# A change to a kernel

A Trainium2 kernel in Tile for eight cores. Each change is traced through the code before it is run; then its result is given, and at the end why.

## The inputs

From the reference program:

~~~python
D_MODEL = 1024
BATCH = 1
SEQ = 2048
DEPTH = 1
CTX_LEN = 256
GRID_W = 64
ROPE_THETA = 10000.0
Q_BLOCK = 128
LN_EPS = 1e-5
RMS_EPS = 1e-6
SUBLN_EPS = 1e-5
MLA_HEADS = 8
MLA_NOPE = 64
MLA_ROPE = 32
MLA_V = 64
MLA_Q_LORA = 384
MLA_KV_LORA = 256
MLA_WIDTH = MLA_HEADS * MLA_V
MLA_SCALE = (MLA_NOPE + MLA_ROPE) ** -0.5
DIFF_HEADS = 4
DIFF_HD = 64
DIFF_WIDTH = DIFF_HEADS * 2 * DIFF_HD
DIFF_SCALE = DIFF_HD ** -0.5
IN_SPLITS = (
    MLA_Q_LORA,
    MLA_KV_LORA,
    MLA_ROPE,
    MLA_WIDTH,
    DIFF_WIDTH,
    DIFF_WIDTH,
    DIFF_WIDTH,
    DIFF_WIDTH,
    2 * D_MODEL,
)
N_IN = sum(IN_SPLITS)
IN_OFFSETS = tuple(int(o) for o in np.cumsum(IN_SPLITS)[:-1])
ALPHA = (2 * DEPTH) ** 0.25
BETA = (8 * DEPTH) ** -0.25
kernel_name = "hybrid_mla_diffattn_dit_layer"
_drawn_inputs = setup_float32
def setup_float32(seed: int = 0) -> dict:
    key = jax.random.key(0)
    ks = jax.random.split(key, 20)
    nrm = lambda k, shape, s: jax.random.normal(k, shape, jnp.float32) * s
    L, D = DEPTH, D_MODEL
    return {
        "x": nrm(ks[0], (BATCH, SEQ, D), 1.0),
        "c": nrm(ks[1], (BATCH, D), 1.0),
        "ctx": nrm(ks[2], (BATCH, CTX_LEN, D), 1.0),
        "c_ctx": nrm(ks[3], (D,), 1.0),
        "w_mod": nrm(ks[4], (L, D, 3 * D), 0.5 * D ** -0.5),
        "b_mod": nrm(ks[5], (L, 3 * D), 0.01),
        "w_in": nrm(ks[6], (L, D, N_IN), D ** -0.5),
        "mla_q_norm": 1.0 + nrm(ks[7], (L, MLA_Q_LORA), 0.01),
        "mla_kv_norm": 1.0 + nrm(ks[8], (L, MLA_KV_LORA), 0.01),
        "w_uq": nrm(ks[9], (L, MLA_Q_LORA, MLA_HEADS * (MLA_NOPE + MLA_ROPE)), MLA_Q_LORA ** -0.5),
        "w_ukv": nrm(ks[10], (L, MLA_KV_LORA, MLA_HEADS * (MLA_NOPE + MLA_V)), MLA_KV_LORA ** -0.5),
        "diff_lambda": nrm(ks[11], (L, 4, DIFF_HD), 0.1),
        "diff_subln": 1.0 + nrm(ks[12], (L, 2 * DIFF_HD), 0.01),
        "w_oa": nrm(ks[13], (L, MLA_WIDTH, D), BETA * MLA_WIDTH ** -0.5),
        "w_ob": nrm(ks[14], (L, DIFF_WIDTH, D), BETA * DIFF_WIDTH ** -0.5),
        "w_out": nrm(ks[15], (L, D, D), BETA * D ** -0.5),
        "ln_g": 1.0 + nrm(ks[16], (L, D), 0.01),
        "ln_b": nrm(ks[17], (L, D), 0.01),
    }
def setup_float32(seed=0):
    import zlib
    import numpy as np
    out = dict(_drawn_inputs(seed))
    spreads = {}
    factors = {'ctx': 8.0,
     'c_ctx': 8.0,
     'b_mod': 8.0,
     'mla_q_norm': 8.0,
     'mla_kv_norm': 8.0,
     'w_uq': 8.0,
     'w_ukv': 6.794,
     'diff_lambda': 8.0,
     'diff_subln': 64.0,
     'w_oa': 6.748,
     'ln_g': 31.871,
     'ln_b': 32.84,
     'w_ob': 3.148}
    for name, (base, spread) in spreads.items():
        noise = np.random.default_rng([zlib.crc32(name.encode()), seed]).standard_normal(out[name].shape)
        drawn = base * np.exp(spread * noise) if base else spread * noise
        out[name] = __import__('jax').numpy.asarray(drawn.astype(out[name].dtype))
    for name, factor in factors.items():
        out[name] = (out[name] * factor).astype(out[name].dtype)
    return out
def setup_inputs():
    return {k: jnp.asarray(v).astype(jnp.bfloat16) for k, v in setup_float32(0).items()}
~~~

## The kernel

This version passes the check below. Parts that the changes do not touch are left out, as marked.

~~~python
import numpy as np
from contextlib import ExitStack
from concourse import mybir
import concourse.bass as bass
from concourse.kernels.custom_comms.mesh import tile_mesh_allgather_device, tile_mesh_alltoall_device
F32 = mybir.dt.float32
R32 = mybir.dt.float32r
BF = mybir.dt.bfloat16
ACT = mybir.ActivationFunctionType
ALU = mybir.AluOpType
AX = mybir.AxisListType
ALL = ("core_a", "core_b", "hbm")
GROUPS = [list(range(8))]
MLA_SCALE = 96.0 ** -0.5
DIFF_SCALE = 64.0 ** -0.5
ALPHA = 2.0 ** 0.25
def input_shard_spec():
    return {
        "x": (None, ALL, None),
        "w_mod": (None, None, ALL),
        "b_mod": (None, ALL),
    }
def _rope_rows(d_dim, half, tok):
    inv = 10000.0 ** (-np.arange(half, dtype=np.float64) / half)
    pos = [tok // 64, tok % 64]
    ang = np.zeros((d_dim, len(tok)))
    for d in range(d_dim):
        ang[d] = pos[d // (2 * half)] * inv[d % half]
    return np.cos(ang), np.sin(ang)
def _rope_perm(d_dim, half):
    p = np.zeros((d_dim, d_dim))
    for d in range(d_dim):
        if d % (2 * half) < half:
            p[d + half, d] = -1.0
        else:
            p[d - half, d] = 1.0
    return p
def kernel(tc, ins, outs):
# ... lines 39 to 43 left out
    for r in range(8):
# ... lines 45 to 47 left out
        td.append(np.tile(np.stack([cd, sd], 1)[:, :, None, :], (2, 1, 2, 1)))
        tq.append(np.tile(np.stack([cq_, sq_], 1), (4, 1, 1)))
# ... lines 50 to 55 left out
    cst_d = nc.inline_tensor(cst.astype(bf16), name="cst_d")
    w_in = ins["w_in"][0].rearrange("(k p) n -> p k n", p=128)
    E = mybir.EngineType
    with ExitStack() as st:
        per = st.enter_context(tc.sbuf_pool(name="per", bufs=1, side="left"))
        wgp = st.enter_context(tc.sbuf_pool(name="wgp", bufs=3, side="left"))
        wk = st.enter_context(tc.sbuf_pool(name="wk", bufs=2, side="left"))
        PE_ = tc.sbuf_pool(name="pe", bufs=1, side="right")
        pe = PE_.__enter__()
        WS = tc.sbuf_pool(name="wsm", bufs=3, side="right")
        wsm = WS.__enter__()
        PA = tc.sbuf_pool(name="pa", bufs=1, side="right")
        pa_ = PA.__enter__()
        PG = tc.psum_pool(name="psg0", bufs=8)
        psg0 = PG.__enter__()
        gen_pool = [psg0]
        st.enter_context(tc.manual_schedule(engines={E.PE, E.DVE, E.Activation, E.Pool, E.SP}))
        U = lambda f, *a: (lambda: f(*a))
        def gen(shape, dtype=F32, name="g"):
            return gen_pool[0].tile(shape, dtype, name=name, tag="g")
        def aux(shape, dtype=F32, name="x"):
            return psx.tile(shape, dtype, name=name, tag="x")
        def wtile(n, name="wg"):
            return wgp.tile([128, 8, n], BF, name=name, tag="wg")
        def stile(shape, name):
            return wsm.tile(shape, BF, name=name, tag="ws")
        def hold(t, src):
            nc.vector.tensor_copy(t, src)
        cin = per.tile([128, 2, 8], BF, name="cin")
        nc.sync.dma_start(out=cin[:, 0, :], in_=ins["c"][0].rearrange("(p k) -> p k", k=8))
        nc.sync.dma_start(out=cin[:, 1, :], in_=ins["c_ctx"].rearrange("(p k) -> p k", k=8))
        bm = per.tile([1, 384], BF, name="bm")
        nc.sync.dma_start(out=bm[:], in_=ins["b_mod"][0:1, :])
        wm = stile([128, 8, 384], "wm")
        nc.scalar.dma_start(out=wm[:], in_=ins["w_mod"][0].rearrange("(p k) n -> p k n", k=8))
        xo = per.tile([128, 2, 1024], BF, name="xo")
        nc.sync.dma_start(out=xo[:], in_=ins["x"][0].rearrange("(i p) d -> p i d", p=128))
        cstb = per.tile([128, 3, 128], BF, name="cstb")
        nc.sync.dma_start(out=cstb[:], in_=cst_d[:, :, :])
        idb, prd = cstb[:, 0, :], cstb[:, 1, :]
        co = pa_.tile([128, 2, 1024], BF, name="co")
        nc.sync.dma_start(out=co[:], in_=ins["ctx"][0].rearrange("(i p) d -> p i d", p=128))
        QTd = per.tile([128, 2176], BF, name="QTd")
        KTd = per.tile([128, 2304], BF, name="KTd")
        Vd = per.tile([128, 18, 129], BF, name="Vd")
        QT = per.tile([128, 2048], R32, name="QT")
        KT = per.tile([128, 2304], R32, name="KT")
        Vm = per.tile([128, 18, 65], BF, name="Vm")
        onf = pe.tile([128, 256], F32, name="onf")
        nc.gpsimd.memset(onf[:], 1.0)
        one4 = per.tile([1, 2, 2], BF, name="one4")
        nc.vector.memset(one4[:], 0.0)
        nc.vector.memset(one4[:, :, 0:1], 1.0)
        onesb = per.tile([128, 128], BF, name="onesb")
# ... lines 110 to 116 left out
        ones = pe.tile([128, 2], R32, name="ones")
        nc.vector.tensor_copy(ones[:], onf[:, 0:2])
        th = per.tile([128, 2, 8], F32, name="th")
        nc.scalar.activation(th[:], cin[:], ACT.Tanh, scale=0.5)
        s2 = per.tile([128, 2, 8], F32, name="s2")
        nc.vector.scalar_tensor_tensor(s2[:], th[:], 1.0, cin[:], op0=ALU.add, op1=ALU.mult)
        nc.vector.tensor_scalar(s2[:], s2[:], 0.5, None, op0=ALU.mult)
        sc = per.tile([128, 8, 2, 2], BF, name="sc")
        nc.vector.tensor_copy(sc[:, :, :, 0], s2[:].rearrange("p v k -> p k v"))
        nc.vector.tensor_tensor(sc[:, :, :, 1], s2[:].rearrange("p v k -> p k v"), sc[:, :, :, 0], op=ALU.subtract)
        for j in range(9):
            nc.scalar.copy(KT[96:128, j * 256:(j + 1) * 256], onf[96:128, :])
        for j in range(4):
            nc.scalar.activation(QT[96:128, j * 256:(j + 1) * 256], onf[96:128, :], ACT.Copy, scale=0.0)
        pm = gen([128, 3, 2, 2])
        for j in range(3):
            for k in range(8):
                nc.tensor.matmul(pm[:, j].rearrange("p v h -> p (v h)"), wm[:, k, j * 128:(j + 1) * 128], sc[:, k].rearrange("p v h -> p (v h)"), start=(k == 0), stop=False)
            nc.tensor.matmul(pm[:, j].rearrange("p v h -> p (v h)"), bm[0:1, j * 128:(j + 1) * 128], one4[:].rearrange("p v h -> p (v h)"), start=False, stop=True)
        m6 = per.tile([128, 3, 2], F32, name="m6")
        nc.vector.tensor_reduce(m6[:], pm[:], axis=AX.X, op=ALU.add)
        mod8 = per.tile([128, 8, 6], F32, name="mod8")
        tile_mesh_allgather_device(tc, mod8[:], m6[:].rearrange("p j v -> p (j v)"), "R p f -> S p R f", replica_groups=GROUPS)
        pid = nc.sync.partition_id()
        pid_act = nc.scalar.partition_id()
        src = m6[0:1, 0, 0:1]
        qnb = pe.tile([128, 5], BF, name="qnb")
        wc1 = stile([128, 8, 288], "wc1")
        wc2 = stile([128, 8, 384], "wc2")
        tabd = pe.tile([128, 2, 2, 256], BF, name="tabd")
        tabq = pe.tile([128, 2, 256], F32, name="tabq")
        wdk, wdq, wdv = wtile(512, "wdk"), wtile(512, "wdq"), wtile(512, "wdv")
        wukv = stile([128, 2, 8, 128], "wukv")
        wukvR = pe.tile([128, 2, 1024], R32, name="wukvR")
        wuqR = pe.tile([128, 3, 768], R32, name="wuqR")
        wcr = pe.tile([128, 2, 128], R32, name="wcr")
        for t in (wc1[0:1, 0, 0:1], qnb[0:1, 0:1], wc2[0:1, 0, 0:1], wdk[0:1, 0, 0:1], tabd[0:1, 0, 0, 0:1], wdq[0:1, 0, 0:1], tabq[0:1, 0, 0:1], wdv[0:1, 0, 0:1]):
            hold(t, src)
        nc.sync.dma_start(out=wc1[:], in_=w_in[:, :, 384:672])
        nc.sync.dma_start(out=qnb[:, 0:3], in_=ins["mla_q_norm"][0].rearrange("(k p) -> p k", p=128))
        nc.sync.dma_start(out=qnb[:, 3:5], in_=ins["mla_kv_norm"][0].rearrange("(k p) -> p k", p=128))
        nc.sync.dma_start(out=wc2[:], in_=w_in[:, :, 0:384])
        nc.sync.dma_start(out=wdk[:], in_=w_in[:, :, 1696:2208])
        nc.sync.dma_start(out=tabd[:], in_=tab_d[bass.ds(pid, 1)].rearrange("o d c b t -> (o d) c b t"))
        nc.sync.dma_start(out=wdq[:], in_=w_in[:, :, 1184:1696])
        nc.sync.dma_start(out=tabq[:], in_=tab_q[bass.ds(pid, 1)].rearrange("o d c t -> (o d) c t"))
        nc.sync.dma_start(out=wukv[:].rearrange("p k h n -> p k (h n)"), in_=ins["w_ukv"][0].rearrange("(k p) n -> p k n", p=128))
        wuq = stile([128, 3, 8, 96], "wuq")
        nc.sync.dma_start(out=wuq[:].rearrange("p k h n -> p k (h n)"), in_=ins["w_uq"][0].rearrange("(k p) n -> p k n", p=128))
        nc.sync.dma_start(out=wdv[:], in_=w_in[:, :, 2208:2720])
        idf = per.tile([128, 128], F32, name="idf")
        nc.vector.tensor_copy(idf[:], idb)
        idr = per.tile([128, 128], R32, name="idr")
        nc.vector.tensor_copy(idr[:], idb)
        prq = pe.tile([128, 128], R32, name="prq")
        nc.vector.tensor_copy(prq[:], cstb[:, 2, :])
        xT = pa_.tile([128, 2, 8, 128], BF, name="xT")
        cT = pa_.tile([128, 2, 8, 128], BF, name="cT")
# ... lines 175 to 180 left out
        for p in range(2):
            pt = gen([128, 8, 128], BF)
            for k in range(8):
                nc.tensor.transpose(pt[:, k, :], co[:, p, k * 128:(k + 1) * 128], idb)
            pts_c.append(pt)
        mod = per.tile([128, 24, 2], F32, name="mod")
        nc.vector.tensor_copy(mod[:].rearrange("p b v -> p (b v)"), mod8[:].rearrange("p r s -> p (r s)"))
        nc.vector.tensor_scalar(mod[:, 8:16, :], mod[:, 8:16, :], 1.0, None, op0=ALU.add)
        for p in range(2):
            nc.vector.tensor_copy(cT[:, p], pts_c[p][:])
        wcR = pa_.tile([128, 8, 672], R32, name="wcR")
        hr = pa_.tile([128, 8, 512], R32, name="hr")
        hball = per.tile([128, 8, 512], BF, name="hball")
# ... lines 194 to 203 left out
        craw = pa_.tile([128, 2, 512], F32, name="craw")
# ... lines 205 to 211 left out
        for t in range(2):
            csq = wk.tile([128, 512], R32, name="csq", tag="w1")
# ... lines 214 to 216 left out
        kraw = pa_.tile([128, 256], R32, name="kraw")
# ... lines 218 to 222 left out
        qn = pe.tile([128, 5], F32, name="qn")
        nc.vector.tensor_copy(qn[:], qnb[:])
        cqR = pe.tile([128, 3, 256], R32, name="cqR")
        csqq = []
        for t in range(3):
# ... lines 228 to 230 left out
            csq = wk.tile([128, 256], R32, name="csq", tag=("w2", "w2", "w3")[t])
# ... lines 232 to 242 left out
        ka = pa_.tile([128, 256], F32, name="ka")
        kb = pa_.tile([128, 256], F32, name="kb")
        krs = pe.tile([128, 256], R32, name="krs")
# ... lines 246 to 260 left out
        def rsqrt(*a):
            for f in rsqrt_steps(*a):
                f()
        sK = pe.tile([64, 8, 256], BF, name="sK")
        sQ = pe.tile([64, 8, 256], BF, name="sQ")
        sV = pe.tile([128, 8, 2, 129], BF, name="sV")
        sMV = pe.tile([128, 8, 2, 65], BF, name="sMV")
        nc.gpsimd.memset(sV[:, :, :, 128:129], 1.0)
        nc.gpsimd.memset(sMV[:, :, :, 64:65], 2.0)
        def qk_mm(w, jj):
            pq_ = gen([128, 2, 256])
            for b in range(2):
                j = 2 * jj + b
                for k in range(8):
                    nc.tensor.matmul(pq_[:, b, :], w[:, k, j * 128:(j + 1) * 128], hball[:, k, 256:512], start=(k == 0), stop=(k == 7))
            qk = wk.tile([128, 2, 256], BF, name="qk", tag="w1")
            nc.scalar.copy(qk[:], pq_[:])
            return qk, jj
        def qk_rope(st_, dst, between=()):
# ... lines 280 to 283 left out
            t1 = wk.tile([128, 2, 256], BF, name="t1", tag="w2")
            nc.vector.tensor_tensor(t1[:], qk[:], tabd[:, 0], op=ALU.mult)
            between[0]()
            t2 = wk.tile([128, 2, 256], BF, name="t2", tag="w3")
# ... lines 288 to 296 left out
        rc6 = pe.tile([128, 3, 6], F32, name="rc6")
# ... lines 298 to 307 left out
        for i in range(6):
            dg = pa_.tile([128, 128], F32, name=f"dgr{i}")
            nc.vector.tensor_scalar(dg[:], idf[:], rc6[:, 2, i:i + 1], None, op0=ALU.mult)
            dgs.append(dg)
        def v_mm(t):
            pv = gen([128, 4, 128])
            for k in range(8):
                nc.tensor.matmul(pv[:].rearrange("p a b -> p (a b)"), hball[:, k, 256 + t * 128:384 + t * 128], wdv[:, k, :], start=(k == 0), stop=(k == 7))
            nc.scalar.copy(sV[:, 0::2, t, 0:128], pv[:])
            nc.scalar.copy(sV[:, 1::2, t, 0:128], pv[:])
# ... lines 318 to 336 left out
        nc.scalar.copy(Vd[:, 0:2, 0:128], pv[:])
        def exchange(pairs):
            with tc.collective(replica_groups=GROUPS, shared_outs=[o for o, _ in pairs], sems=len(pairs)) as cc:
                for (o, i), sem in zip(pairs, cc.sems):
                    if len(i.shape) == 3:
                        cc.remote_dma_broadcast_einops(o, i, remote_sem=sem, rearrange="R p S f -> S p R f")
                    else:
                        cc.remote_dma_broadcast_einops(o, i, remote_sem=sem, repeat="R p f -> S p R f")
                for (o, _), sem in zip(pairs, cc.sems):
                    cc.wait_inc(sem, 16, acquire=[o])
        exchange([(KTd[0:64, 256:2304].rearrange("d (r i) -> d r i", r=8), sK[:]),
                  (QTd[0:64, 0:2048].rearrange("d (r i) -> d r i", r=8), sQ[:]),
                  (Vd[:, 2:18, :].rearrange("p (r t) d -> p r (t d)", r=8), sV[:].rearrange("p h t d -> p h (t d)"))])
        nc.vector.tensor_tensor(ka[96:128], kraw[96:128], tabq[96:128, 0, :], op=ALU.mult)
        nc.vector.tensor_tensor(kb[96:128], prot[96:128], tabq[96:128, 1, :], op=ALU.mult)
        nc.vector.tensor_tensor(krs[64:96], ka[96:128], kb[96:128], op=ALU.add)
        kax = per.tile([64, 1], F32, name="kax")
        kab = per.tile([64, 1], BF, name="kab")
        nc.vector.tensor_reduce(kax[:], KTd[0:64, 256:2304], axis=AX.X, op=ALU.max, apply_absolute_value=True)
        nc.vector.tensor_scalar(kab[:], kax[:], -1.01, None, op0=ALU.mult)
        def chunk(Q, rows, c):
            return Q[0:rows, 0:2048].rearrange("d (r p i) -> d p r i", r=8, p=2)[:, c // 2, 4 * (c % 2):4 * (c % 2) + 4, :]
        HD = dict(i=0, Q=QTd, K=KTd, mr=64, sr=128, V=Vd, dv=128, scale=DIFF_SCALE)
        HM = dict(i=1, Q=QT, K=KT, mr=96, sr=128, V=Vm, dv=64, scale=MLA_SCALE)
        nmax = per.tile([128, 2, 4, 4], R32, name="nmax")
        xmax = per.tile([128, 2, 5], F32, name="xmax")
        rcp = per.tile([128, 2, 1], F32, name="rcp")
        xmr = per.tile([128, 5], F32, name="xmr")
        nmr = per.tile([128, 4], F32, name="nmr")
        def max_piece(H, c, qt, g):
            nm, mx = nmax[:, H["i"], c], xmax[:, qt % 2]
            q0 = (4 * (c % 2) + qt) * 256 + (c // 2) * 128
            n = 512 if g < 4 else 256
            pm_ = gen([128, 512])
            nc.tensor.matmul(pm_[:, 0:n], H["Q"][0:H["mr"], q0:q0 + 128], H["K"][0:H["mr"], g * 512:g * 512 + n], start=True, stop=True)
            nc.vector.tensor_reduce(mx[:, g:g + 1], pm_[:, 0:n], axis=AX.X, op=ALU.max)
            if g == 4:
                nc.vector.tensor_reduce(nm[:, qt:qt + 1], mx, axis=AX.X, op=ALU.max, negate=True)
        def max_full(H, c):
            return [(0.26 if g < 4 else 0.13, U(max_piece, H, c, qt, g)) for qt in range(4) for g in range(5)] + [(0.3, U(max_end, H, c))]
        def max_bound(H, c):
            qa = wk.tile([64, 4, 128], BF, name="qa", tag="w2") if c == 0 else p2.tile([64, 4, 128], BF, name=f"qa{c}")
            fs["qa", c] = qa
            nc.vector.scalar_tensor_tensor(qa[:], chunk(H["Q"], 64, c), -1.0, chunk(H["Q"], 64, c), op0=ALU.mult, op1=ALU.max)
        def max_bound2(H, c):
            qa, pb = fs["qa", c], gen([128, 4])
            for qt in range(4):
                nc.tensor.matmul(pb[:, qt:qt + 1], qa[:, qt, :], kab[:], start=True, stop=True)
            nm = nmax[:, H["i"], c]
            nc.vector.scalar_tensor_tensor(nm, pb[:], 60.0 / DIFF_SCALE, nm, op0=ALU.add, op1=ALU.min)
        def max_ctx(H, c, u):
            pm_ = gen([128, 2, 256])
            for i in range(2):
                q0 = (4 * (c % 2) + 2 * u + i) * 256 + (c // 2) * 128
                nc.tensor.matmul(pm_[:, i, :], H["Q"][0:H["mr"], q0:q0 + 128], H["K"][0:H["mr"], 0:256], start=True, stop=True)
            nc.vector.tensor_reduce(nmax[:, H["i"], c, 2 * u:2 * u + 2], pm_[:], axis=AX.X, op=ALU.max, negate=True)
        def max_end(H, c):
            nm = nmax[:, H["i"], c]
            ptm = gen([1, 4, 128])
            for qt in range(4):
                nc.tensor.matmul(ptm[:, qt, :], nm[:, qt:qt + 1], idr[:], start=True, stop=True)
            r = H["mr"]
            nc.vector.tensor_copy(chunk(H["Q"], r + 1, c)[r:r + 1], ptm[:])
        fs = {}
        max_bound(HD, 0)
        max_ctx(HD, 0, 0)
# ... lines 403 to 409 left out
                nc.tensor.matmul(rqp[:, b, i * 128:(i + 1) * 128], onf[:, 0:128], dgs[4 + i][:], start=True, stop=True)
        rq = pe.tile([128, 2, 256], F32, name="rq")
        rkvs = wk.tile([128, 512], F32, name="rkvs", tag="w1")
        nc.scalar.copy(rkvs[:], rkv[:])
        nc.scalar.copy(rq[:], rqp[:])
        max_bound2(HD, 0)
        max_end(HD, 0)
        ckv = pe.tile([128, 2, 512], R32, name="ckv")
        for t in range(2):
            nc.vector.scalar_tensor_tensor(ckv[:, t, :], craw[:, t, :], qn[:, 3 + t:4 + t], rkvs[:], op0=ALU.mult, op1=ALU.mult)
        PA.__exit__(None, None, None)
        WS.__exit__(None, None, None)
        PG.__exit__(None, None, None)
        PS = tc.sbuf_pool(name="ps", bufs=1, side="right")
        ps_ = PS.__enter__()
        sMK = ps_.tile([64, 8, 256], R32, name="sMK")
        sMQ = ps_.tile([96, 8, 256], R32, name="sMQ")
        p2 = st.enter_context(tc.sbuf_pool(name="p2", bufs=1, side="left"))
        pp = st.enter_context(tc.sbuf_pool(name="pp", bufs=4, side="left"))
        pst = st.enter_context(tc.psum_pool(name="pst", bufs=3))
        psx = st.enter_context(tc.psum_pool(name="psx", bufs=1))
        psa = st.enter_context(tc.psum_pool(name="psa", bufs=2))
        psg = st.enter_context(tc.psum_pool(name="psg", bufs=2))
        gen_pool[0] = psg
        def mla_k(jj):
            pk = gen([128, 2, 256])
            for b in range(2):
                j = 2 * jj + b
                for k in range(2):
                    nc.tensor.matmul(pk[:, b, :], wukvR[:, k, j * 128:(j + 1) * 128], ckv[:, k, 256:512], start=(k == 0), stop=(k == 1))
            nc.scalar.copy(sMK[:, 4 * jj:4 * jj + 3:2, :], pk[0:64])
            nc.vector.tensor_copy(sMK[:, 4 * jj + 1:4 * jj + 4:2, :], pk[64:128])
        def mla_v(t):
            pv = gen([128, 8, 64])
            for k in range(2):
                nc.tensor.matmul(pv[:].rearrange("p a b -> p (a b)"), ckv[:, k, 256 + t * 128:384 + t * 128], wukvR[:, k, 512:1024], start=(k == 0), stop=(k == 1))
            nc.scalar.copy(sMV[:, :, t, 0:64], pv[:])
        def mla_kv_ctx():
            pkn = gen([128, 256])
            for k in range(2):
                nc.tensor.matmul(pkn[:], wcr[:, k, :], ckv[:, k, 0:256], start=(k == 0), stop=(k == 1))
            nc.scalar.copy(KT[0:64, 0:256], pkn[0:64, :])
            pvm = gen([128, 2, 64])
            for i in range(2):
                for k in range(2):
                    nc.tensor.matmul(pvm[:, i, :], ckv[:, k, i * 128:(i + 1) * 128], wcr[:, k, 64:128], start=(k == 0), stop=(k == 1))
            nc.scalar.copy(Vm[:, 0:2, 0:64], pvm[:])
        def mla_rope():
            pr_ = gen([128, 2, 256])
            for b in range(2):
                for k in range(3):
                    nc.tensor.matmul(pr_[:, b, :], wuqR[:, k, b * 128:(b + 1) * 128], cqR[:, k, :], start=(k == 0), stop=(k == 2))
            qs = ps_.tile([128, 2, 256], R32, name="qs")
            nc.vector.tensor_tensor(qs[:], pr_[:], rq[:], op=ALU.mult)
            ta = ps_.tile([128, 2, 256], F32, name="ta")
            for b in range(2):
                nc.gpsimd.tensor_tensor(ta[:, b, :], qs[:, b, :], tabq[:, 0, :], op=ALU.mult)
            fs["rope"] = qs, ta
        def mla_nope(jj):
            pn = gen([128, 2, 256])
            for b in range(2):
                j = 2 * jj + b
                for k in range(3):
                    nc.tensor.matmul(pn[:, b, :], wuqR[:, k, 256 + j * 128:384 + j * 128], cqR[:, k, :], start=(k == 0), stop=(k == 2))
            for o in range(2):
                nc.vector.tensor_tensor(sMQ[0:64, 4 * jj + o:4 * jj + o + 3:2, :], pn[64 * o:64 * o + 64], rq[64 * o:64 * o + 64], op=ALU.mult)
        def mla_rope_end():
            qs, ta = fs["rope"]
            prt = gen([128, 2, 256])
            nc.tensor.matmul(prt[:], prq[:], qs[:], start=True, stop=True)
            tb = ps_.tile([128, 2, 256], F32, name="tb")
            for b in range(2):
                nc.vector.tensor_tensor(tb[:, b, :], prt[:, b, :], tabq[:, 1, :], op=ALU.mult)
            for hh in range(4):
                nc.vector.tensor_tensor(sMQ[64:96, hh:hh + 5:4, :], ta[32 * hh:32 * hh + 32], tb[32 * hh:32 * hh + 32], op=ALU.add)
        def mla_exchange():
            exchange([(KT[64:96, 256:2304].rearrange("d (r i) -> d r i", r=8), krs[64:96]),
                      (KT[0:64, 256:2304].rearrange("d (r i) -> d r i", r=8), sMK[:]),
                      (Vm[:, 2:18, :].rearrange("p (r t) d -> p r (t d)", r=8), sMV[:].rearrange("p h t d -> p h (t d)")),
                      (QT[0:96, :].rearrange("d (r i) -> d r i", r=8), sMQ[:])])
        wgs = {}
        scr = per.tile([1, 16], BF, name="scr")
        def after(i, src):
            nc.sync.dma_start(out=scr[0:1, i:i + 1], in_=src)
        def gate_load(b):
            base = (672, 2720, 3232, 3744, 4256, 4768)[b]
            wgs[b] = wtile(512)
            nc.sync.dma_start(out=wgs[b][:], in_=w_in[:, :, base:base + 512])
        after(0, sV[0:1, 7, 1, 0:1])
        gate_load(1)
# ... lines 500 to 503 left out
        gT = p2.tile([128, 8, 256], BF, name="gT")
        thT = p2.tile([128, 16, 256], BF, name="thT")
        def gate_unit(b, jj):
            box = {}
            def mm(i, k0):
                if "p" not in box:
                    box["p"] = aux([128, 2, 256])
                j = 2 * jj + i
                for k in range(k0, k0 + 4):
                    nc.tensor.matmul(box["p"][:, i, :], wgs[b][:, k, j * 128:(j + 1) * 128], hball[:, k, 256:512], start=(k == 0), stop=(k == 7))
            def end():
                pg, j0 = box["p"], b * 4 + 2 * jj
                if b < 2:
                    tg = wk.tile([128, 2, 256], BF, name="tg", tag="w2")
                    gg = wk.tile([128, 2, 256], BF, name="gg", tag="w3")
                    nc.scalar.activation(tg[:], pg[:], ACT.Tanh, scale=0.5)
                    nc.scalar.copy(gg[:], pg[:])
                    nc.gpsimd.tensor_tensor(tg[:], tg[:], gg[:], op=ALU.mult)
                    nc.gpsimd.tensor_tensor(gT[:, j0:j0 + 2, :], tg[:], gg[:], op=ALU.add)
                else:
                    nc.scalar.activation(thT[:, j0 - 8:j0 - 6, :], pg[:], ACT.Tanh, scale=0.5)
            def last():
                mm(1, 4)
                end()
            return [(0.5, U(mm, 0, 0)), (0.5, U(mm, 0, 4)), (0.5, U(mm, 1, 0)), (0.5, last)]
        sub = per.tile([128, 1], F32, name="sub")
        subb = per.tile([128, 1], BF, name="subb")
        nlam = per.tile([128, 1], F32, name="nlam")
        fo = woab = wout = lng = lnb = dl = gbc = og1 = st6 = mv = epst = None
        def open_last():
            nonlocal fo, woab, wout, lng, lnb, dl, gbc, og1, st6, mv, epst
# ... lines 535 to 537 left out
            woab = fo.tile([128, 8, 1024], BF, name="woab")
            wout = fo.tile([128, 8, 1024], BF, name="wout")
            nc.sync.dma_start(out=subb[:], in_=ins["diff_subln"][0].rearrange("(p o) -> p o", o=1))
            lng = fo.tile([128, 1024], BF, name="lng")
            lnb = fo.tile([128, 1024], BF, name="lnb")
            nc.sync.dma_start(out=lng[:], in_=ins["ln_g"][0].partition_broadcast(128))
            nc.sync.dma_start(out=lnb[:], in_=ins["ln_b"][0].partition_broadcast(128))
            dl = fo.tile([128, 4, 64], BF, name="dl")
# ... lines 546 to 553 left out
            for i in range(2):
                nc.sync.dma_start(out=wout[:, 4 * i:4 * i + 4, :], in_=ins["w_out"][0].rearrange("(k p) n -> p k n", p=128)[:, 4 * i:4 * i + 4, :])
                after(9 + i, wout[0:1, 4 * i + 3, 1023:1024])
            gate_load(2)
            after(7, wgs[2][0:1, 7, 511:512])
            gate_load(0)
            gbc = fo.tile([128, 1024], BF, name="gbc")
            og1 = fo.tile([128, 2, 8, 512], BF, name="og")
            st6 = fo.tile([128, 2, 6], F32, name="st6")
            mv = fo.tile([128, 6], F32, name="mv")
            epst = fo.tile([128, 1], F32, name="epst")
            nc.gpsimd.memset(epst[:], 1e-5 / ALPHA ** 2)
        def prep_lam():
            nc.vector.tensor_scalar(sub[:], subb[:], 0.5 * (1.0 - (0.8 - 0.6)), None, op0=ALU.mult)
            lp = fo.tile([128, 2, 64], F32, name="lp")
            nc.vector.tensor_tensor(lp[:], dl[:, 0::2, :], dl[:, 1::2, :], op=ALU.mult)
            ls = fo.tile([128, 2], F32, name="ls")
            nc.vector.tensor_reduce(ls[:], lp[:], axis=AX.X, op=ALU.add)
            le = fo.tile([128, 2], F32, name="le")
            nc.scalar.activation(le[:], ls[:], ACT.Exp)
            nc.vector.tensor_tensor(nlam[:], le[:, 1:2], le[:, 0:1], op=ALU.subtract)
            nc.vector.tensor_scalar(nlam[:], nlam[:], -(0.8 - 0.6), None, op0=ALU.add)
        def prep_wob(k):
            nc.gpsimd.tensor_scalar(woab[:, 4 + k, :], woab[:, 4 + k, :], sub[:], None, op0=ALU.mult)
        dg8 = p2.tile([128, 8, 128], BF, name="dg8")
        def prep_diag(j):
            nc.gpsimd.tensor_scalar(dg8[:, j, :], idb, mod[:, 16 + j, 0:1], 0.5 / ALPHA, op0=ALU.mult, op1=ALU.mult)
        def prep_gate(h):
            pgb = aux([128, 4, 128])
            for j in range(4):
                nc.tensor.matmul(pgb[:, j, :], onesb[:], dg8[:, 4 * h + j, :], start=True, stop=True)
            nc.vector.tensor_copy(gbc[:, h * 512:(h + 1) * 512], pgb[:].rearrange("p a b -> p (a b)"))
        def prep_wout(k):
            nc.gpsimd.tensor_tensor(wout[:, k, :], wout[:, k, :], gbc[:], op=ALU.mult)
        oDa = p2.tile([128, 16, 128], BF, name="oDa")
        oD = [oDa[:, 8 * p:8 * p + 8] for p in range(2)]
        oM = [p2.tile([128, 8, 64], BF, name=f"oM{p}") for p in range(2)]
        rD = [p2.tile([128, 8, 128], BF, name=f"rD{p}") for p in range(2)]
        rM = [p2.tile([128, 8, 64], BF, name=f"rM{p}") for p in range(2)]
        def norm_d(p):
            od = fo.tile([128, 4, 128], F32, name="od")
            nc.vector.scalar_tensor_tensor(od[:], rD[p][:, 1::2, :], nlam[:], rD[p][:, 0::2, :], op0=ALU.mult, op1=ALU.add)
            sq = fo.tile([128, 4, 128], F32, name="sq")
            nc.vector.tensor_tensor(sq[:], od[:], od[:], op=ALU.mult)
            ms = fo.tile([128, 4], F32, name="ms")
            nc.vector.tensor_reduce(ms[:], sq[:], axis=AX.X, op=ALU.add)
            mt = fo.tile([128, 3, 4], F32, name="mt")
            rsqrt(mt[:, 2], ms[:], 128.0, 1e-5, (mt[:, 0], mt[:, 1]))
            odn = fo.tile([128, 4, 128], BF, name=f"odn{p}")
            for h in range(4):
                nc.vector.tensor_scalar(odn[:, h, :], od[:, h, :], mt[:, 2, h:h + 1], None, op0=ALU.mult)
            fs["odn", p] = odn
        def trans(p, m):
            if m == 0:
                fs["oT", p] = fo.tile([128, 8, 128], BF, name=f"oT{p}")
            oT = fs["oT", p]
            ptt = gen([128, 4, 128], BF)
            lo = 4 - 4 * m
            for t in range(4):
                src = fs["odn", p][:, t, :] if m == 0 else rM[p][:, 2 * t:2 * t + 2, :].rearrange("p a b -> p (a b)")
                nc.tensor.transpose(ptt[:, t, :], src, idb)
            nc.vector.tensor_tensor(oT[:, lo:lo + 4, :], ptt[:], gT[:, lo:lo + 4, p * 128:(p + 1) * 128], op=ALU.mult)
        def branch(p, m, h):
            box = {}
            lo = 4 - 4 * m
            def mm(j):
                if j == 0:
                    box["p"] = gen([128, 4, 128])
                    if (m, h) == (0, 0):
                        fs["ub", p] = fo.tile([128, 8, 128], BF, name=f"ub{p}")
                        fs["uT", p] = fo.tile([128, 8, 128], BF, name=f"uT{p}")
                oT, pa = fs["oT", p], box["p"]
                dc = (h * 4 + j) * 128
                for k in range(4):
                    nc.tensor.matmul(pa[:, j, :], woab[:, lo + k, dc:dc + 128], oT[:, lo + k, :], start=(k == 0), stop=(k == 3))
                if j < 3:
                    return
                ub, uT = fs["ub", p], fs["uT", p]
                hs = slice(h * 4, h * 4 + 4)
                if m == 0:
                    nc.vector.scalar_tensor_tensor(ub[:, hs, :], thT[:, 8 + h * 4:12 + h * 4, p * 128:(p + 1) * 128], 1.0, pa[:], op0=ALU.add, op1=ALU.mult)
                else:
                    ua = fo.tile([128, 4, 128], BF, name="ua")
                    nc.vector.scalar_tensor_tensor(ua[:], thT[:, hs, p * 128:(p + 1) * 128], 1.0, pa[:], op0=ALU.add, op1=ALU.mult)
                    nc.vector.tensor_tensor(uT[:, hs, :], ua[:], ub[:, hs, :], op=ALU.add)
            return [(0.27, U(mm, j)) for j in range(4)]
        def zx(p, h):
            fs["z", h] = gen([128, 512])
            nc.tensor.matmul(fs["z", h][:], idb, xo[:, p, h * 512:(h + 1) * 512], start=True, stop=False)
        def zhalf(p, h):
            def mm(j):
                pz = fs["z", h]
                nc.tensor.matmul(pz[:], fs["uT", p][:, j, :], wout[:, j, h * 512:(h + 1) * 512], start=False, stop=(j == 7))
                if j == 7:
                    nc.vector.bn_stats(out=st6[:, h, :], in_=pz[:])
            return [(0.27, U(mm, j)) for j in range(8)]
        def lnorm(p, fast):
            nc.vector.bn_aggr(out=mv[:, 0:2], in_=st6[:])
            if fast:
                nc.scalar.activation(mv[:, 2:3], mv[:, 1:2], ACT.Sqrt, bias=epst[:])
            else:
                rsqrt(mv[:, 3:4], mv[:, 1:2], 1.0, 1e-5 / ALPHA ** 2, (mv[:, 4:5], mv[:, 5:6]))
            t, zn = [], []
            for h in range(2):
                t.append(fo.tile([128, 512], F32, name=f"zt{h}"))
                zn.append(fo.tile([128, 512], BF, name=f"zn{p}{h}"))
                hs = slice(h * 512, (h + 1) * 512)
                nc.vector.scalar_tensor_tensor(t[h][:], fs["z", h][:], mv[:, 0:1], lng[:, hs], op0=ALU.subtract, op1=ALU.mult)
                if fast and h == 0:
                    nc.vector.reciprocal(mv[:, 3:4], mv[:, 2:3])
            nc.vector.scalar_tensor_tensor(zn[0][:], t[0][:], mv[:, 3:4], lnb[:, 0:512], op0=ALU.mult, op1=ALU.add)
            if fast:
                t2 = fo.tile([128, 512], BF, name="zt2")
                nc.scalar.activation(t2[:], t[1][:], ACT.Copy, scale=mv[:, 3:4])
                nc.vector.tensor_tensor(zn[1][:], t2[:], lnb[:, 512:1024], op=ALU.add)
            else:
                nc.vector.scalar_tensor_tensor(zn[1][:], t[1][:], mv[:, 3:4], lnb[:, 512:1024], op0=ALU.mult, op1=ALU.add)
            fs["zn", p] = zn
        def send(cc, p, og):
            for h in range(2):
                cc.remote_dma_broadcast_einops(og[h], fs["zn", p][h][:], remote_sem=cc.sems[h], repeat="R p f -> S p R f")
            for h in range(2):
                cc.wait_inc(cc.sems[h], 16, acquire=[og[h]])
        def store(p, og):
            o4 = out[0].rearrange("(r a i) d -> a i r d", r=8, a=2)[p]
            for h in range(2):
                nc.sync.dma_start(out=o4[:, :, h * 512:(h + 1) * 512], in_=og[h])
        def send0():
            og = fs["og"] = [wtile(512, f"og{h}")[:] for h in range(2)]
            with tc.collective(replica_groups=GROUPS, shared_outs=og, sems=2) as cc:
                send(cc, 0, og)
        chunks = [(HD, c) for c in range(4)] + [(HM, c) for c in range(4)]
        ptr = p2.tile([128, 2, 128], BF, name="ptr")
        okf = p2.tile([128, 4, 4], BF, name="okf")
        steps_ = [(n, kt) for n in range(8) for kt in range(18)]
        pts = {}
        pos = {}
        def scores(H, c, kt):
            ps = pst.tile([128, 4, 128], F32, name="ps")
            nc.tensor.matmul(ps[:], H["K"][0:H["sr"], kt * 128:(kt + 1) * 128], chunk(H["Q"], H["sr"], c), start=True, stop=True)
            pt = pp.tile([128, 4, 128], BF, name="pt")
            nc.scalar.activation(pt[:], ps[:], ACT.Exp, scale=H["scale"])
            return pt
        def accumulate(H, po, pt, kt):
            per_bank = 4 // len(po)
            for qt in range(4):
                nc.tensor.matmul(po[qt // per_bank][:, qt % per_bank, :], pt[:, qt, :], H["V"][:, kt, :],
                                 start=(kt == 0 and qt % per_bank == 0), stop=(kt == 17), skip_group_check=True)
        def finish(H, c, po):
            dv, n = H["dv"], po[0].shape[1]
            rc = wk.tile([128, 4, 1], F32, name="rc")
            o = (oD if dv == 128 else oM)[c // 2]
            for bk in range(len(po)):
                nc.vector.reciprocal(rc[:, bk * n:(bk + 1) * n, :], po[bk][:, :, dv:dv + 1])
            for bk in range(len(po)):
                r = 4 * (c % 2) + bk * n
                nc.vector.tensor_tensor(o[:, r:r + n, :], po[bk][:, :, 0:dv], rc[:, bk * n:(bk + 1) * n, :].to_broadcast([128, n, dv]), op=ALU.mult)
        def s_kt(i):
            n, kt = steps_[i]
            H, c = chunks[n]
            pts[i] = scores(H, c, kt)
        def pv_kt(i):
            n, kt = steps_[i]
            H, c = chunks[n]
            if kt == 0:
                nb = 1 if H["dv"] == 64 else 2
                pos[n] = [psa.tile([128, 4 // nb, H["dv"] + 1], F32, name="po") for _ in range(nb)]
            po = pos[n]
            accumulate(H, po, pts.pop(i), kt)
            if kt == 17:
                finish(H, c, po)
                if n < 4:
                    per_bank = 4 // len(po)
                    for bk in range(len(po)):
                        nc.vector.tensor_scalar(okf[:, n, bk * per_bank:(bk + 1) * per_bank], po[bk][:, :, H["dv"]], 1e-20, None, op0=ALU.is_gt)
        flg = {}
        def flag(lo, hi):
            w = (hi - lo) * 4
            pf = gen([1, w])
            nc.tensor.matmul(pf[:], onesb[:, 0:1], okf[:, lo:hi, :].rearrange("p a b -> p (a b)"), start=True, stop=True)
            fs_ = p2.tile([1, 2], F32, name=f"fs{lo}")
            nc.vector.tensor_reduce(fs_[:, 0:1], pf[:], axis=AX.X, op=ALU.add)
            fi = p2.tile([1, 1], mybir.dt.int32, name=f"fi{lo}")
            nc.vector.tensor_scalar(fi[:], fs_[:, 0:1], 128.0 * w - 0.5, None, op0=ALU.is_lt)
            flg[lo] = fi
        def redo(lo, hi):
            v = nc.values_load(flg[lo][0:1, 0:1], min_val=0, max_val=1)
            with tc.If(v > 0):
                with tc.For_i(2 * lo, 2 * hi, 1) as i:
                    off = (i // 4) * 128 + ((i // 2) % 2) * 1024 + (i % 2) * 512
                    for qt in range(2):
                        for g in range(5):
                            n = 512 if g < 4 else 256
                            pm_ = gen([128, 512])
                            nc.tensor.matmul(pm_[:, 0:n], QTd[0:64, bass.ds(off + qt * 256, 128)], KTd[0:64, g * 512:g * 512 + n], start=True, stop=True)
# ... lines 749 to 755 left out
                    po = gen([128, 2, 129])
                    for kt in range(18):
                        ps = aux([128, 2, 128])
                        nc.tensor.matmul(ps[:], KTd[:, kt * 128:(kt + 1) * 128], qc(0, 128), start=True, stop=True)
                        nc.scalar.activation(ptr[:], ps[:], ACT.Exp, scale=DIFF_SCALE)
                        for qt in range(2):
                            nc.tensor.matmul(po[:, qt, :], ptr[:, qt, :], Vd[:, kt, :], start=(kt + qt == 0), stop=(kt == 17), skip_group_check=True)
                    nc.vector.reciprocal(rcp[:], po[:, :, 128:129])
                    nc.vector.tensor_tensor(oDa[:, bass.ds(2 * i, 2), :], po[:, :, 0:128], rcp[:].to_broadcast([128, 2, 128]), op=ALU.mult)
        def run(pieces):
            for _, f in pieces:
                f()
        def spread_over(pieces, lo, hi, slots):
            total = sum(c for c, _ in pieces) + 1e-9
            at = 0.0
            for c, f in pieces:
                slots[min(hi - 1, lo + int((hi - lo) * at / total))].append(f)
                at += c
        whole = lambda pieces: (sum(c for c, _ in pieces), U(run, pieces))
        Z = lambda f, *a: [(0.0, U(f, *a))]
        S3 = 18
        slots = [[[] for _ in range(S3)] for _ in range(8)]
        every = [slots[n][q] for n in range(8) for q in range(S3)]
        for n in range(3):
            H, c = chunks[n + 1]
            spread_over(Z(max_bound, H, c), 4, 5, slots[n])
            spread_over([(0.3, U(max_ctx, H, c, 0)), (0.3, U(max_ctx, H, c, 1)), (0.3, U(max_bound2, H, c)), (0.3, U(max_end, H, c))], 8, 15, slots[n])
        mla_prep = [U(mla_k, 0), U(mla_k, 1), U(mla_v, 0), U(mla_v, 1), mla_rope, U(mla_nope, 0), U(mla_nope, 1), mla_rope_end, mla_kv_ctx, mla_exchange, open_last]
        spread_over([(1.0, f) for f in mla_prep], 1, 12, slots[0])
        spread_over([p for c in range(4) for p in max_full(HM, c)], S3, 4 * S3 - 1, every)
        gates = [[] for _ in every]
        spread_over([p for b in (1, 4, 5) for jj in range(2) for p in gate_unit(b, jj)] + [(0.4, U(prep_gate, 0)), (0.4, U(prep_gate, 1))] + [p for jj in range(2) for p in gate_unit(3, jj)], 6, 4 * S3, gates)
        for q, g in enumerate(gates):
            for i, f in enumerate(g):
                every[q].insert(2 * i + 1, f)
        spread_over([(1, U(prep_diag, j)) for j in range(8)], 2, S3, slots[1])
        spread_over([(1, prep_lam)] + [(1, U(prep_wob, k)) for k in range(4)], 0, 6, slots[3])
        spread_over([(1, U(prep_wout, k)) for k in range(8)], 4, S3, slots[3])
        spread_over([whole(gate_unit(b, jj)) for b in (2, 0) for jj in range(2)], 12, S3 + 10, slots[4] + slots[5])
        spread_over(Z(flag, 0, 4), 3, 4, slots[4])
        spread_over(Z(redo, 0, 4) + Z(exchange, [(rD[p][:], oD[p]) for p in range(2)]), 7, 8, slots[4])
        spread_over(Z(norm_d, 0), 13, 14, slots[4])
        spread_over(Z(norm_d, 1), 3, 4, slots[5])
        spread_over([(0.3, U(trans, 0, 0))] + branch(0, 0, 0) + branch(0, 0, 1), 10, S3, slots[5])
        spread_over(Z(exchange, [(rM[0][:], oM[0][:])]), 0, 1, slots[6])
        spread_over([(0.3, U(trans, 0, 1))] + branch(0, 1, 0) + branch(0, 1, 1) + [(0.3, U(zx, 0, 0)), (0.3, U(zx, 0, 1))] + zhalf(0, 0) + zhalf(0, 1), 4, 15, slots[6])
        spread_over(Z(lnorm, 0, False) + Z(send0), 16, 17, slots[6])
        spread_over([(0.3, U(trans, 1, 0))] + branch(1, 0, 0) + branch(1, 0, 1), 4, 17, slots[7])
        s_kt(0)
        s_kt(1)
        for i, (n, kt) in enumerate(steps_):
            if i + 2 < len(steps_):
                s_kt(i + 2)
            for f in slots[n][kt]:
                f()
            pv_kt(i)
        nc.scalar.activation(mv[:, 5:6], epst[:], ACT.Sqrt)
        exchange([(rM[1][:], oM[1][:])])
        for h in range(2):
            fs["z", h] = pst.tile([128, 512], F32, name="ps")
        for i in range(5):
            for h in range(2):
                nc.tensor.matmul(fs["z", h][:], idb, xo[:, 1, h * 512:(h + 1) * 512], start=True, stop=(i < 4))
        after(11, rM[1][0:1, 7, 63:64])
        store(0, fs["og"])
        og = [og1[:, h] for h in range(2)]
        with tc.collective(replica_groups=GROUPS, shared_outs=og, sems=2) as cc:
            trans(1, 1)
            for h in range(2):
                run(branch(1, 1, h))
            for h in range(2):
                run(zhalf(1, h))
            lnorm(1, True)
            send(cc, 1, og)
        store(1, og)
~~~

## The check

Each version is built for the chip and then run in the instruction-level simulator with its race detector on. The run must end, and the outputs must be finite and agree with the reference within bounds. A version can fail by a data race, a semaphore race, a deadlock, NaN or inf, wrong values, a read of memory that it has not written, or a refusal by the build. The simulator fills memory that was never written with NaN and refuses most reads of bytes that still belong to an earlier tile. Tile gives a tile its slot at its first write; tiles of one tag take their slots in the order in which the code first writes them, while other ready work may be reordered; a deadlock over slots is found when the kernel is built. The race detector takes semaphore waits and drains, with what follows from them, as order. Queue order serves between TensorE's matmuls and transposes, except in the row-tile case below; on another engine it does not order a compute instruction's write after an earlier compute instruction's read, whatever the distance. It also counts as data races, when nothing orders them, two engines on one PSUM bank and 32-partition quadrant, reads included; two matmuls from different row tiles of one tiling mode into one bank and quadrant; and two Pool instructions in which different Q7 cores both read or both write the same 16 partitions, the cores being counted from each operand's start partition. A wait on an engine's compute instruction covers its earlier compute instructions. Most reads of SBUF or PSUM bytes last written under another tensor's name are refused, padding included.

## Change 1, to the kernel above

~~~diff
--- before.py
+++ after.py
@@ -87,7 +87,7 @@
         bm = per.tile([1, 384], BF, name="bm")
         nc.sync.dma_start(out=bm[:], in_=ins["b_mod"][0:1, :])
         wm = stile([128, 8, 384], "wm")
-        nc.scalar.dma_start(out=wm[:], in_=ins["w_mod"][0].rearrange("(p k) n -> p k n", k=8))
+        nc.sync.dma_start(out=wm[:], in_=ins["w_mod"][0].rearrange("(p k) n -> p k n", k=8))
         xo = per.tile([128, 2, 1024], BF, name="xo")
         nc.sync.dma_start(out=xo[:], in_=ins["x"][0].rearrange("(i p) d -> p i d", p=128))
         cstb = per.tile([128, 3, 128], BF, name="cstb")
@@ -425,7 +425,7 @@
         sMK = ps_.tile([64, 8, 256], R32, name="sMK")
         sMQ = ps_.tile([96, 8, 256], R32, name="sMQ")
         p2 = st.enter_context(tc.sbuf_pool(name="p2", bufs=1, side="left"))
-        pp = st.enter_context(tc.sbuf_pool(name="pp", bufs=4, side="left"))
+        pp = st.enter_context(tc.sbuf_pool(name="pp", bufs=6, side="left"))
         pst = st.enter_context(tc.psum_pool(name="pst", bufs=3))
         psx = st.enter_context(tc.psum_pool(name="psx", bufs=1))
         psa = st.enter_context(tc.psum_pool(name="psa", bufs=2))
@@ -653,21 +653,21 @@
                 nc.scalar.activation(mv[:, 2:3], mv[:, 1:2], ACT.Sqrt, bias=epst[:])
             else:
                 rsqrt(mv[:, 3:4], mv[:, 1:2], 1.0, 1e-5 / ALPHA ** 2, (mv[:, 4:5], mv[:, 5:6]))
-            t, zn = [], []
-            for h in range(2):
-                t.append(fo.tile([128, 512], F32, name=f"zt{h}"))
-                zn.append(fo.tile([128, 512], BF, name=f"zn{p}{h}"))
-                hs = slice(h * 512, (h + 1) * 512)
-                nc.vector.scalar_tensor_tensor(t[h][:], fs["z", h][:], mv[:, 0:1], lng[:, hs], op0=ALU.subtract, op1=ALU.mult)
-                if fast and h == 0:
-                    nc.vector.reciprocal(mv[:, 3:4], mv[:, 2:3])
-            nc.vector.scalar_tensor_tensor(zn[0][:], t[0][:], mv[:, 3:4], lnb[:, 0:512], op0=ALU.mult, op1=ALU.add)
+            zn = [fo.tile([128, 512], BF, name=f"zn{p}{h}") for h in range(2)]
+            t = [fo.tile([128, 512], F32, name="zt0"), fo.tile([128, 512], BF if fast else F32, name=f"zt1{p}")]
+            z0, z1, mean, rstd, g, b = fs["z", 0], fs["z", 1], mv[:, 0:1], mv[:, 3:4], lng, lnb
+            nc.vector.scalar_tensor_tensor(t[0][:], z0[:], mean, g[:, 0:512], op0=ALU.subtract, op1=ALU.mult)
             if fast:
-                t2 = fo.tile([128, 512], BF, name="zt2")
-                nc.scalar.activation(t2[:], t[1][:], ACT.Copy, scale=mv[:, 3:4])
-                nc.vector.tensor_tensor(zn[1][:], t2[:], lnb[:, 512:1024], op=ALU.add)
+                nc.vector.reciprocal(rstd, mv[:, 2:3])
+                nc.vector.scalar_tensor_tensor(mv[:, 4:5], mean, -1.0, rstd, op0=ALU.mult, op1=ALU.mult)
+                nc.scalar.activation(t[1][:], z1[:], ACT.Identity, scale=rstd, bias=mv[:, 4:5])
+            nc.vector.scalar_tensor_tensor(zn[0][:], t[0][:], rstd, b[:, 0:512], op0=ALU.mult, op1=ALU.add)
+            if fast:
+                nc.vector.tensor_tensor(t[1][:], t[1][:], g[:, 512:1024], op=ALU.mult)
+                nc.vector.tensor_tensor(zn[1][:], t[1][:], b[:, 512:1024], op=ALU.add)
             else:
-                nc.vector.scalar_tensor_tensor(zn[1][:], t[1][:], mv[:, 3:4], lnb[:, 512:1024], op0=ALU.mult, op1=ALU.add)
+                nc.vector.scalar_tensor_tensor(t[1][:], z1[:], mean, g[:, 512:1024], op0=ALU.subtract, op1=ALU.mult)
+                nc.vector.scalar_tensor_tensor(zn[1][:], t[1][:], rstd, b[:, 512:1024], op0=ALU.mult, op1=ALU.add)
             fs["zn", p] = zn
         def send(cc, p, og):
             for h in range(2):
@@ -797,18 +797,21 @@
         spread_over(Z(norm_d, 0), 13, 14, slots[4])
         spread_over(Z(norm_d, 1), 3, 4, slots[5])
         spread_over([(0.3, U(trans, 0, 0))] + branch(0, 0, 0) + branch(0, 0, 1), 10, S3, slots[5])
-        spread_over(Z(exchange, [(rM[0][:], oM[0][:])]), 0, 1, slots[6])
+        spread_over(Z(exchange, [(rM[0][:], oM[0][:])]), 1, 2, slots[6])
         spread_over([(0.3, U(trans, 0, 1))] + branch(0, 1, 0) + branch(0, 1, 1) + [(0.3, U(zx, 0, 0)), (0.3, U(zx, 0, 1))] + zhalf(0, 0) + zhalf(0, 1), 4, 15, slots[6])
         spread_over(Z(lnorm, 0, False) + Z(send0), 16, 17, slots[6])
         spread_over([(0.3, U(trans, 1, 0))] + branch(1, 0, 0) + branch(1, 0, 1), 4, 17, slots[7])
         s_kt(0)
         s_kt(1)
         for i, (n, kt) in enumerate(steps_):
-            if i + 2 < len(steps_):
-                s_kt(i + 2)
+            for a in ((2,) if n < 4 else (2, 3) if kt % 2 == 0 else ()):
+                if i + a < len(steps_):
+                    s_kt(i + a)
             for f in slots[n][kt]:
                 f()
-            pv_kt(i)
+            if i:
+                pv_kt(i - 1)
+        pv_kt(len(steps_) - 1)
         nc.scalar.activation(mv[:, 5:6], epst[:], ACT.Sqrt)
         exchange([(rM[1][:], oM[1][:])])
         for h in range(2):
~~~

### Trace

1. The hunks, in order.
 a. The load of `wm` (tag "ws", 8·384 bf16) moves from the Activation queue to the SP queue.
 b. Pool `pp` goes from 4 to 6 slots of `pt`, 1024 bytes per partition each.
 c. `lnorm` is rewritten. It has tiles `zn{p}{h}`, `zt0`, `zt1{p}`, and columns 2 to 4 of `mv`. On the fast path ACT reads `fs["z", 1]` in PSUM.
 d. `exchange` of `oM[0]` into `rM[0]` moves from slot (6,0) to (6,1).
 e. The main loop issues scores two at a time for n ≥ 4 and runs `pv_kt` one step later. It touches `pst`, `pp`, `psa`, `pts`, `oD`, `oM` and `okf`.

2. Hunk a. On SP the order becomes cin, cin, bm, wm, xo. `wm` is the first "ws" tile, so its DMA waits for no earlier tile. Readers are the matmuls `wm[:, k, j * 128:(j + 1) * 128]`, which wait on the DMA's own completion. The Trainium skill's DMA page says that SP and ACT both feed the same 16 engines and that only the completion semaphore orders a reader. No order was drawn from the queue before, so none is lost. The descriptor count is about 128 runs over 16 engines, far below 65,535.

3. Hunk b, space. Growth is 2·1024 = 2048 bytes on the left side. For the late phase the printed left tiles come to roughly 50 KB for `per`, 24,576 for `wgp`, about 8.2 KB for `wk`, about 30 KB for `p2` and now 6144 for `pp`. `fo` prints about 85 KB (three 16,384 tiles, then the small ones). That is about 204,000 of about 212,800 bytes. Hidden lines, `open_last` among them, may hold more tiles, so the total cannot be formed exactly. The printed lines show some 8 KB of room.

4. Hunk c also alters `fo`. Before: `zt0` 2048, `zt1` 2048, `zt2` 1024. After: `zt0` 2048, `zt10` 2048 (p=0, F32), `zt11` 1024 (p=1, bf16). The sum stays 5120. Could names collide? `zn00, zn01, zn10, zn11` and `zt0, zt10, zt11` are all distinct. Only `zt0` is shared, and its p=0 reader, the `zn[0]` instruction, is far earlier than p=1's first write.

5. Hunk c, p=0. `mean` comes from `bn_aggr`, `rstd` = `mv[:, 3:4]` from `rsqrt` (whose steps are partly left out and unchanged). t0 = (z0−mean)·g, zn0 = t0·rstd+b, then t1 and zn1 likewise with columns 512:1024. This is the old arithmetic in a new order, all on DVE, each reading one PSUM tensor. Both z tiles are `gen` tiles filling the two `psg` slots. The next `gen` is `trans(1, 0)` at (7,4), after these reads. No slot cycle arises.

6. Hunk c, p=1. ACT writes `mv[:, 2:3]` = sqrt(var+eps). DVE makes t0, then `reciprocal(rstd, mv[:, 2:3])`, then `mv[:, 4:5]` = (mean·−1)·rstd. ACT computes rstd·z1 − mean·rstd through `ACT.Identity, scale=rstd, bias=mv[:, 4:5]`. DVE multiplies by g and adds b. Algebraically this is the layer norm. Were all columns written first? Columns 0 and 1 come from `bn_aggr`, 2 from ACT, 3 and 4 from DVE just before their readers, in the same tile `mv`.

7. Legality there. An ACTIVATE takes per-partition scale and bias operands, computes `func(scale * in + bias)`, and may read PSUM. The Trainium skill's ScalarE page places the cheap functions in every table set, and identity is listed there as a 1 ULP function. If a load were needed, the compiler places it. Output is bf16 in SBUF. The in-place `tensor_tensor(t[1], t[1], g)` uses one identical pattern for input and output, with both inputs in SBUF starting at partition 0, so no quadrant mismatch.

8. Does ACT on z1 collide with another engine on that bank? `fs["z", h]` for p=1 is two `pst` tiles, each 512 F32 = one bank. DVE's `bn_stats` on z1 precedes `bn_aggr`, and ACT waits for column 4, a later DVE instruction. A wait on an engine's compute instruction covers its earlier compute instructions. The matmuls into z1 are finished before `bn_stats`. Before ACT reads z1, DVE's remaining PSUM work was on z0, another bank. `zn[0]` reads only SBUF. No conflicting access remains.

9. Precision. The normalized half is rounded to bf16, then its product with g (about 32) again, then the sum with b. The older path rounded at t2 and at the sum. That is one more relative error near 2^-9, with b near 0.3 and so no serious cancellation. It is comparable to the bf16 output's own rounding. No reduction is done in bf16.

10. Hunk e, coverage of scores. Before the loop: 0, 1. For n<4, i=0 gives 2, and i=71 gives 73. At i=72 (n=4, kt=0): 74, 75. i=73: none. i=74: 76, 77. i=140: 142, 143. i=142: 144 and 145 fail the bound. Since 18 is even, kt parity equals i parity, so each index appears once.

11. Coverage of `pv_kt`. i=0: none; i=1 does 0; i=72 does 71; i=143 does 142; the line after the loop does 143. Each `pts.pop(i)` finds its key: pv(i−1) runs at i, long after its scores.

12. Slots of `pp`. At even i in n ≥ 4, pt i−1, i, i+1, i+2, i+3 are live: 5 of 6. Exp of i+3 takes the slot of i−3, whose pv was issued in iteration i−2. PE never has to pass a score that waits on a later pv. With `pst` at 3 banks, score i+3 takes the bank of score i, released by its exp, which was issued earlier. A deadlock over either tag does not follow.

13. `psa`, 2 slots. n=3 uses both for its two `po`. `finish` and the `okf` reads occur in pv(71) at i=72. pos[4] is first written in pv(72) at i=73. The order of allocation and release is the same as before, only shifted. `skip_group_check` and the start flags are unaltered.

14. Do slot functions now run before a delayed finish? n=3 finishes at the end of iteration 72, (4,0). `flag` at (4,3) reads `okf` after that, and `redo` and the `oD` exchange at (4,7) too. n=5 finishes in pv(107) at the end of (6,0). With the exchange left at (6,0) it would have preceded that write; at (6,1), i=109, it follows. `trans(0, 1)` reads `rM[0]` from (6,4), after the exchange's `wait_inc`. n=7 finishes in the trailing `pv_kt`, before `exchange([(rM[1][:], oM[1][:])])`.

15. Do the earlier scores of n ≥ 4 outrun their row 96? `max_full` for all four HM chunks is spread over indices 18 to 70. Score 72 is issued at i=70, but it uses chunk 0, done early. The new lookahead of 3 first reaches chunk 1 (score 90) at i=88, after all of them. K and Q come from `mla_exchange` in slots[0].

16. `redo` at i=79 sits between scores 80, 81 and pv(78). The body, partly left out, writes `ptr`, `rcp` and `oDa` in the printed lines, and uses `gen` and `aux`, not `pp`, `pst` or `psa`. Pending pt tiles crossed the `If` before as well.

17. Weighing: no fault was met. The riskiest new access is the `oM[0]` send with the late finish; `spread_over(Z(exchange, [(rM[0][:], oM[0][:])]), 1, 2, slots[6])` closes it. Next is ACT's read of z1, closed by its need of `mv[:, 4:5]`. What remains open is the exact space total and the extra rounding, both with margin on the printed lines. The forecast is a pass.

Verdict before the run: it passes the check (chance of passing: 88 in 100).

### Result

The version passed the check.

## Why change 1 passed

A near version read memory that it had not written, or went out of bounds:

~~~text
concourse.bass_interp.WorkerFailure: Worker process crashed during simulation: 3 (exit code 1), 4 (exit code 1), 5 (exit code 1), 7 (exit code 1), 8 (exit code 1)
Worker 3 raised RuntimeError: Attempt to read data for sbuf tensor oM0_758 (id: 108) accessed memory that's potentially conflicting with
- wcR_299 (line 191, id: 46)
(The other workers' errors are in this exception's `raised`, and on stderr.)
~~~

From that version to this one:

~~~diff
--- before.py
+++ after.py
@@ -798,5 +798,5 @@
         spread_over(Z(norm_d, 1), 3, 4, slots[5])
         spread_over([(0.3, U(trans, 0, 0))] + branch(0, 0, 0) + branch(0, 0, 1), 10, S3, slots[5])
-        spread_over(Z(exchange, [(rM[0][:], oM[0][:])]), 0, 1, slots[6])
+        spread_over(Z(exchange, [(rM[0][:], oM[0][:])]), 1, 2, slots[6])
         spread_over([(0.3, U(trans, 0, 1))] + branch(0, 1, 0) + branch(0, 1, 1) + [(0.3, U(zx, 0, 0)), (0.3, U(zx, 0, 1))] + zhalf(0, 0) + zhalf(0, 1), 4, 15, slots[6])
         spread_over(Z(lnorm, 0, False) + Z(send0), 16, 17, slots[6])
~~~

The weak place is the last write of `oM[0]`. Chunk n=5 is (HM, 1), so `finish` writes `o[:, r:r + n, :]` with r=4 and n=4: rows 4 to 7 of `oM[0]`. Chunk n=4 fills rows 0 to 3.

In the kernel before the change, `pv_kt(i)` ran `finish` for n=5 at i=107, and the exchange in slot (6,0), i=108, came after it; that order protected the old slot. The change runs `pv_kt(i - 1)` after the slot functions. So n=5 finishes in `pv_kt(107)` at the end of i=108, after anything placed in slot (6,0).

Slot `1, 2` puts the exchange at i=109, behind that write. `trans(0, 1)`, which reads `rM[0]`, starts only at slot 4.

The near version differs only in `0, 1`. Its send read all of `oM[0]` with rows 4 to 7 not yet written under that name. The message names a read of `oM0_758` over bytes of `wcR_299`, a tile of the closed pool `pa_`. The checker's text decides it: most reads of bytes last written under another tensor's name are refused, and the message shows this one was. Tile orders a read after writes traced before it, so code order had to supply the write first.

On a chip. No chip run of this version is shown, and a pass in the simulator leaves that open.

The trace in hindsight. The forecast was right. Step 14 decided it: it put n=5's finish at the end of (6,0) and said the exchange left there "would have preceded that write"; the near run bears this out.

Step 5 is false in "all on DVE, each reading one PSUM tensor": of its four instructions only the two that subtract `mean` read PSUM; both `zn` ones read SBUF. Step 15 is only loose in "lookahead of 3 first reaches chunk 1 (score 90) at i=88": score 90 is 88+2 and the lookahead of 3 gives 91, but both are issued at i=88 and both lie in chunk 1, so its conclusion holds.

The pass settles step 3's space total, which left-out lines kept open, and step 9's rounding within the check's bounds. Step 16 rested partly on the left-out body of `redo`.

To carry over. When a software pipeline delays a consumer step by one iteration, recheck every slot function that uses the result of a chunk's last step, especially one placed in the first slot of the next chunk.
